# A change to a kernel

A Trainium2 kernel in Tile. Each change is traced through the code before it is run; then its result is given, and at the end why.

## The inputs

From the reference program:

~~~python
D_MODEL = 1024
BATCH = 1
SEQ = 256
DEPTH = 2
N_HEADS = 16
HEAD_DIM = D_MODEL // N_HEADS
MOBA_BLOCK = 256
MOBA_TOPK = 3
Q_CHUNK = 32
ROPE_THETA = 10000.0
RWKV_HEAD = 64
RWKV_HEADS = D_MODEL // RWKV_HEAD
DECAY_LORA = 64
AAA_LORA = 64
GATE_LORA = 128
LNX_EPS = 64e-5
D_FF = ((8 * D_MODEL // 3 + 127) // 128) * 128
CONV_WIDTH = 3
N_MIXERS = 2
N_ATTN_LAYERS = (DEPTH + N_MIXERS - 1) // N_MIXERS
N_RWKV_LAYERS = DEPTH // N_MIXERS
RMS_EPS = 1e-6
kernel_name = 'moba_rwkv7_convffn_hybrid'
_first_inputs = setup_inputs
_narrow_inputs = setup_inputs
~~~

The reference program's inputs, by name, type and shape:

~~~text
x: float32 [1, 256, 1024]
norm_mix: float32 [2, 1024]
norm_ffn: float32 [2, 1024]
norm_final: float32 [1024]
attn_w_qkv: float32 [1, 1024, 3072]
attn_w_o: float32 [1, 1024, 1024]
rwkv_mu: float32 [1, 6, 1024]
rwkv_w_rkv: float32 [1, 3, 1024, 1024]
rwkv_w0: float32 [1, 1024]
rwkv_w1: float32 [1, 1024, 64]
rwkv_w2: float32 [1, 64, 1024]
rwkv_a0: float32 [1, 1024]
rwkv_a1: float32 [1, 1024, 64]
rwkv_a2: float32 [1, 64, 1024]
rwkv_g1: float32 [1, 1024, 128]
rwkv_g2: float32 [1, 128, 1024]
rwkv_k_k: float32 [1, 1024]
rwkv_k_a: float32 [1, 1024]
rwkv_r_k: float32 [1, 16, 64]
rwkv_lnx_w: float32 [1, 1024]
rwkv_lnx_b: float32 [1, 1024]
rwkv_w_o: float32 [1, 1024, 1024]
ffn_w_gate: float32 [2, 1024, 2816]
ffn_w_up: float32 [2, 1024, 2816]
ffn_conv_w: float32 [2, 3, 2816]
ffn_conv_b: float32 [2, 2816]
ffn_w_down: float32 [2, 2816, 1024]
~~~

## The kernel

This version passes the check below. Parts that the changes do not touch are left out, as marked.

~~~python
import math
from contextlib import ExitStack, nullcontext
from itertools import chain
import concourse.bass as bass
import concourse.tile as tile
from concourse import mybir
F32 = mybir.dt.float32
F32R = mybir.dt.float32r
I32 = mybir.dt.int32
AF = mybir.ActivationFunctionType
OP = mybir.AluOpType
AX = mybir.AxisListType.X
S, D, H, N, FF = 256, 1024, 16, 64, 2816
KT, FT, C = D // 128, FF // 128, 128
NB = 17
RMS_EPS, LNX_EPS = 1e-6, 64e-5
DEC = math.exp(-0.5)
NEG = -1e30
VEC = {}
_o = 0
for _n, _w in (("mix0", 8), ("mix1", 8), ("ffn0", 8), ("ffn1", 8), ("final", 8), ("mu", 48), ("w0", 8), ("a0", 8),
               ("k_k", 8), ("k_a", 8), ("r_k", 8), ("lnx_w", 8), ("lnx_b", 8), ("cw0", 66), ("cw1", 66),
# ... lines 23 to 25 left out
NVEC = _o
CON = {}
# ... lines 28 to 32 left out
NCON = _o
class Ring:
    def __init__(self, tl, n, width):
        self.tl, self.n, self.w, self.i = tl, n, width, 0
    def next(self):
        i = self.i % self.n
        self.i += 1
        return self.tl[:, i * self.w:(i + 1) * self.w]
def weave(gens, *others):
    gens, others, live = list(gens), list(others), []
    while gens or live or others:
        if gens:
            live.append(gens.pop(0))
        for group in (live, others):
            for g in list(group):
                try:
                    next(g)
                except StopIteration:
                    group.remove(g)
class Trunk:
    def __init__(self, ctx, tc, a):
        self.tc, self.nc, self.a = tc, tc.nc, a
        nc = self.nc
        pool = lambda n, b, **k: ctx.enter_context(tc.tile_pool(name=n, bufs=b, **k))
        self.cst = pool("cst", 1)
        self.rawp = pool("rawp", 4)
        self.wp = pool("wp", 4)
        self.bp = pool("bp", NB)
        self.wk = pool("wk", 2)
        self.psum = pool("psum", 4, space=bass.MemoryType.PSUM)
        self.h = self.cst.tile([128, KT, S], F32, name="h")
        self.con = self.cst.tile([128, NCON], F32, name="con")
        self.vec = self.cst.tile([128, NVEC], F32, name="vec")
        self.eps = self.cst.tile([128, 3], F32, name="eps")
        nc.vector.memset(self.eps[:, 0:1], RMS_EPS)
        nc.vector.memset(self.eps[:, 1:2], LNX_EPS)
    def table(self, func, after):
        self.nc.scalar.activation(self.eps[:, 2:3], after[:, 0:1], func, scale=0.0)
    def b(self, shape, dt=F32, name="b"):
        return self.bp.tile(shape, dt, name=name, tag="b")
    def acc(self, shape):
        return self.psum.tile(shape, F32, name="acc", tag="acc")
    def pt(self, shape):
        return self.psum.tile(shape, F32, name="pt", tag="pt", bufs=2)
    def pu(self, shape):
        return self.psum.tile(shape, F32, name="pu", tag="pu", bufs=2)
    def t1(self, name="t1"):
        return self.wk.tile([128, S], F32, name=name, tag="t1", bufs=4)
    def t2(self, name="t2"):
        return self.wk.tile([128, 2, S], F32, name=name, tag="t2", bufs=3)
    def v(self, name, i):
        o = VEC[name] + i
        return self.vec[:, o:o + 1]
    def c(self, name, lo=0, n=128):
        o = CON[name] + lo
        return self.con[:, o:o + n]
    def raw(self):
        return self.rawp.tile([128, 1024], F32, name="raw")
    def pieces(self, dram, n, own=0, after=False, fine=0):
        for i in range(n):
            raw = self.raw()
            t = (self.b if i >= n - own else self.wp.tile)([128, 2, 1024], F32R, name="whl")
            w = 512 if i < fine else 1024
            for o in range(0, 1024, w):
                r = raw[:, o:o + w]
                with self.tc.issue_after(self.dma.ins) if after else nullcontext():
                    self.dma = self.nc.sync.dma_start(r, dram[i // 2][:, i % 2 * 1024 + o:i % 2 * 1024 + o + w])
                self.split_act(t[:, 0, o:o + w], t[:, 1, o:o + w], r)
            yield t[:, 0], t[:, 1]
    def split_act(self, hi, lo, src):
        return self.nc.scalar.copy(hi, src), self.nc.vector.tensor_sub(lo, src, hi.bitcast(F32))
    def mm3(self, out, lh, ll, rh, rl, start, stop):
        mm = self.nc.tensor.matmul
        mm(out, lhsT=lh, rhs=rh, start=start, stop=False, skip_group_check=True)
        mm(out, lhsT=lh, rhs=rl, start=False, stop=False, skip_group_check=True)
        mm(out, lhsT=ll, rhs=rh, start=False, stop=stop, skip_group_check=True)
    def begin(self, gname, split=True, tok=False):
        self.g, self.tok = gname, tok
        self.ss = self.wk.tile([128, S], F32, name="ss")
        self.xhi = self.xlo = None
        if split:
            self.xhi = self.b([128, KT, S], F32R, "xhi")
            self.xlo = self.b([128, KT, S], F32R, "xlo")
        self.hg = self.b([128, KT, S], name="hg") if gname == "final" else None
    def finish(self, kt):
        nc, h = self.nc, self.h[:, kt]
        if self.xhi is not None:
            g = self.v(self.g, kt)
            nc.scalar.activation(self.xhi[:, kt], h, AF.Identity, scale=g)
            nc.vector.scalar_tensor_tensor(self.xlo[:, kt], h, g, self.xhi[:, kt].bitcast(F32),
                                           op0=OP.mult, op1=OP.subtract)
        if kt == 0:
            nc.scalar.activation(self.ss, h, AF.Square)
        elif kt < 7 or self.tok:
            sq = self.t1("sq")
            nc.scalar.activation(sq, h, AF.Square)
            nc.vector.tensor_add(self.ss, self.ss, sq)
        else:
            self.s7 = self.wk.tile([128, S], F32, name="s7", bufs=1)
            nc.scalar.activation(self.s7, h, AF.Square)
        if self.hg is not None:
            nc.scalar.activation(self.hg[:, kt], h, AF.Copy, scale=self.v(self.g, kt))
    def rstd_tok(self):
        nc = self.nc
        ps = self.pt([128, 2])
        part = [self.ss] if self.tok else [self.ss, self.s7]
        for t in range(2):
            for i, z in enumerate(part):
                nc.tensor.matmul(ps[:, t:t + 1], lhsT=z[:, t * 128:t * 128 + 128], rhs=self.c("mean", 0, 1),
                                 start=t == i == 0, stop=i == len(part) - 1, skip_group_check=True)
        r = self.wk.tile([128, 2], F32, name="rtok")
        nc.scalar.activation(r, ps, AF.Sqrt, bias=self.eps[:, 0:1])
        nc.vector.reciprocal(r, r)
        return r
    def rstd(self):
        r = self.rstd_tok()
        ps = self.pt([128, S])
        for t in range(2):
            self.nc.tensor.transpose(ps[:, t * 128:t * 128 + 128], r[:, t:t + 1].to_broadcast([128, 128]),
                                     self.c("ident"))
        return ps
    def out_proj(self, w, gname, split=True):
        nc = self.nc
        ps = []
        late = []
        for kt in range(KT):
            z = yield
# ... lines 160 to 186 left out
        for lo, n in ((0, 1), (1, 1), (2, 2), (4, 2), (6, 2)):
# ... lines 188 to 193 left out
    def attention(self, nxt="ffn0"):
        nc = self.nc
        xhi, xlo = self.xhi, self.xlo
        V = self.b([128, 2, D], name="V")
# ... lines 198 to 204 left out
        def unit(g, t):
# ... lines 206 to 217 left out
            if rt is None:
                rt = self.rstd_tok()
                self.table(AF.Exp, rt)
                cs = self.wk.tile([128, 2, 2, 64], F32, name="cs", bufs=1)
# ... lines 222 to 247 left out
        def soft(j):
# ... lines 249 to 258 left out
            st = self.wk.tile([128, 4, 2, 2], F32, name="st", bufs=4)
# ... lines 260 to 278 left out
            if j == H // 2 - 1:
                self.table(AF.Sqrt, p[:, 1])
        def mix(kt):
            po = self.pu([128, S])
            for e in range(2):
                hd, o = 2 * kt + e, slice(64 * e, 64 * e + 64)
                vv = slice(hd * 64, hd * 64 + 64)
                p = ptb[hd // 5][:, hd % 5]
                nc.tensor.matmul(po[o], lhsT=V[:, 0, vv], rhs=p[:, :256], start=True, stop=False,
                                 skip_group_check=True)
                nc.tensor.matmul(po[o, 128:], lhsT=V[:, 1, vv], rhs=p[:, 256:], start=False, stop=True,
                                 skip_group_check=True)
            self.split_act(oh[:, kt], ol[:, kt], po)
            return oh[:, kt], ol[:, kt]
        units = chain.from_iterable(unit(g, t) for g, t in ((1, 0), (1, 1), (0, 2), (1, 2)))
        for _ in chain(unit(0, 0), unit(0, 1)):
            pass
        z = []
        def early():
            for _ in range(13):
                yield
            for kt in range(4):
                z.append(mix(kt))
                yield
        oh = self.b([128, KT, S], F32R, "oh")
        ol = self.b([128, KT, S], F32R, "ol")
        weave(chain.from_iterable((soft(j), iter(())) for j in range(H // 2)), units, early())
        wo = self.out_proj(self.pieces(self.a["wo0"], KT, own=4), nxt)
        next(wo)
        for kt in range(KT):
            if kt >= 4:
                z.append(mix(kt))
            wo.send(z[kt])
    def ffn(self, l, nxt, split=True, ahead=iter(())):
        nc = self.nc
        xhi, xlo = self.xhi, self.xlo
        rs = self.wk.tile([128, S], F32, name="rs", bufs=1)
        nc.scalar.copy(rs, self.rstd())
        gb = self.b([128, 3, 2, S + 2], name="gb")
        nc.gpsimd.memset(gb[:, :, :, 0:2], 0.0)
        tmp = Ring(self.b([128, 2048], name="ftmp"), 8, 256)
        hh = [(self.b([128, 8, S], F32R, "hh"), self.b([128, 8, S], F32R, "hl")) for _ in range(3)]
        w = self.pieces(self.a[f"wgu{l}"], 2 * FT)
        for f in range(FT):
            ps = self.acc([128, 2, S])
            for u in range(2):
                hi, lo = next(w)
                for kt in range(KT):
                    k = slice(kt * 128, kt * 128 + 128)
                    self.mm3(ps[:, u], hi[:, k], lo[:, k], xhi[:, kt], xlo[:, kt], kt == 0, kt == 7)
            g = gb[:, f % 3]
            nc.vector.tensor_mul(g[:, :, 2:], ps, rs[:, None, :].to_broadcast([128, 2, S]))
            cw = lambda i: self.v(f"cw{l}", f * 3 + i)
            t = tmp.next()
            nc.scalar.activation(t, g[:, 0, 2:], AF.Identity, scale=cw(2), bias=self.v(f"cb{l}", f))
            nc.vector.scalar_tensor_tensor(t, g[:, 0, 1:S + 1], cw(1), t, op0=OP.mult, op1=OP.add)
            nc.vector.scalar_tensor_tensor(t, g[:, 0, 0:S], cw(0), t, op0=OP.mult, op1=OP.add)
            nc.scalar.activation(t, t, AF.Silu)
            nc.vector.tensor_mul(t, t, g[:, 1, 2:])
            self.split_act(hh[f // 8][0][:, f % 8], hh[f // 8][1][:, f % 8], t)
        self.table(AF.Sqrt, t)
        self.begin(nxt, split)
        w = self.pieces(self.a[f"wd{l}"], FT)
        blk = 0
        for fo in range(KT):
            ps = self.acc([128, S])
            for f in range(FT):
                if blk % 8 == 0:
                    hi, lo = next(w)
                    if blk >= 56 and blk % 16 == 8:
                        next(ahead, None)
                k = slice(blk % 8 * 128, blk % 8 * 128 + 128)
                blk += 1
                self.mm3(ps, hi[:, k], lo[:, k], hh[f // 8][0][:, f % 8], hh[f // 8][1][:, f % 8],
                         f == 0, f == FT - 1)
            nc.vector.tensor_add(self.h[:, fo], self.h[:, fo], ps)
            self.finish(fo)
    def keys_ahead(self):
        for w in self.pieces(self.a["wk"], KT, own=KT, after=True):
            self.ahead.append(w)
            yield
    def rwkv(self, nxt="ffn1"):
        nc, a, tc = self.nc, self.a, self.tc
        mm = nc.tensor.matmul
        ident, sel = self.c("ident"), self.c("sel", 0, 2)
        headr = self.wk.tile([128, 128], F32R, name="headr", bufs=1)
        nc.gpsimd.tensor_copy(headr, self.c("head"))
        wk = self.ahead
        l1 = self.b([128, 2, KT, 128], name="l1")
        nc.sync.dma_start(l1[:, 0], a["w1a1"])
        nc.sync.dma_start(l1[:, 1], a["g1"])
        l1m = self.b([128, KT, 128], name="l1m")
        for o, n in ((0, 1), (64, 4)):
            m = self.vec[:, VEC["mu"] + n * 8:VEC["mu"] + n * 8 + 8, None]
            nc.vector.tensor_mul(l1m[:, :, o:o + 64], l1[:, 0, :, o:o + 64], m.to_broadcast([128, KT, 64]))
        omk = self.wk.tile([128, KT], F32, name="omk", bufs=1)
        nc.vector.tensor_scalar(omk, self.vec[:, VEC["k_a"]:VEC["k_a"] + KT], -1.0, 1.0, op0=OP.mult, op1=OP.add)
        rs = self.rstd()
        self.table(AF.Sigmoid, rs)
        xn = self.b([128, KT, S + 1], name="xn")
        nc.gpsimd.memset(xn[:, :, 0:1], 0.0)
        xx = self.b([128, KT, S], name="xx")
        def mix(dst, n, kt):
            return nc.vector.scalar_tensor_tensor(dst, xx[:, kt], self.v("mu", n * 8 + kt), xn[:, kt, 1:],
                                                  op0=OP.mult, op1=OP.add)
        def hilo():
            return self.b([128, KT, S], F32R, "mhi"), self.b([128, KT, S], F32R, "mlo")
        def mix2(x, n, kt):
            t = self.t1("mx")
            return mix(t, n, kt), *self.split_act(x[0][:, kt], x[1][:, kt], t)
        pwa, pg = self.pt([128, S]), self.pu([128, S])
        def lora(kt):
            nc.vector.scalar_tensor_tensor(xn[:, kt, 1:], self.h[:, kt], self.v("mix1", kt), rs,
                                           op0=OP.mult, op1=OP.mult)
            nc.vector.tensor_sub(xx[:, kt], xn[:, kt, :S], xn[:, kt, 1:])
            mm(pwa, lhsT=l1[:, 0, kt], rhs=xn[:, kt, 1:], start=kt == 0, stop=False)
            t = self.t1("mx")
            mix(t, 5, kt)
            mm(pwa, lhsT=l1m[:, kt], rhs=xx[:, kt], start=False, stop=kt == 7)
            mm(pg, lhsT=l1[:, 1, kt], rhs=t, start=kt == 0, stop=kt == 7)
        xk = hilo()
        pk = []
        def key(fo, kts):
            f = slice(fo * 128, fo * 128 + 128)
            for kt in kts:
                self.mm3(pk[fo // 2][:, fo % 2], wk[kt][0][:, f], wk[kt][1][:, f], xk[0][:, kt], xk[1][:, kt],
                         kt == 0 and fo % 2 == 0, kt == 7)
        KK = self.b([128, KT, S], name="KK")
        A = self.b([128, KT, S], name="A")
        cm = self.b([128, KT, 2, C + 1], name="cm")
        nc.gpsimd.memset(cm[:, :, :, 0:1], 0.0)
        KE = self.b([128, KT, S], name="KE")
        E2 = self.b([128, KT, 2, C], name="E2")
        E1, E2f = cm, E2.rearrange("p k c t -> p k (c t)")
        Bh, Kt, Kh = A, KK, KE
        xv = hilo()
        l2 = self.b([128, 2, D], name="l2")
        nc.sync.dma_start(l2[:, 0], a["w2a2"])
        nc.sync.dma_start(l2[:, 1], a["g2"])
        lt = self.wk.tile([128, S], F32, name="lt", bufs=1)
        gt = self.wk.tile([128, S], F32, name="gt", bufs=1)
        mid = self.wk.tile([128, KT, 2], F32, name="mid", bufs=1)
        fac = self.wk.tile([128, KT], F32, name="fac", bufs=1)
        two = [slice(2 * p, 2 * p + 2) for p in range(4)]
        def rates(p):
            pw, pa = self.pt([128, 2, S]), self.pu([128, 2, S])
            for e in range(2):
                f = slice((2 * p + e) * 128, (2 * p + e) * 128 + 128)
                mm(pw[:, e], lhsT=l2[:64, 0, f], rhs=lt[:64], start=True, stop=True)
                mm(pa[:, e], lhsT=l2[64:, 0, f], rhs=lt[64:], start=True, stop=True)
            sg = [self.t1("sg") for _ in range(2)]
            for e in range(2):
                fo = 2 * p + e
                nc.scalar.activation(sg[e], pw[:, e], AF.Sigmoid, bias=self.v("w0", fo))
                nc.scalar.activation(A[:, fo], pa[:, e], AF.Sigmoid, bias=self.v("a0", fo))
            return sg
        def decays(p, sg):
            j = two[p]
            for e in range(2):
                fo = 2 * p + e
                for c in range(2):
                    nc.vector.tensor_tensor_scan(cm[:, fo, c, 1:], self.c("ones"), sg[e][:, c * C:c * C + C], 0.0,
                                                 op0=OP.mult, op1=OP.add)
                nc.scalar.activation(KE[:, fo], A[:, fo], AF.Identity, scale=self.v("k_a", fo),
                                     bias=omk[:, fo:fo + 1])
            nc.vector.tensor_copy(mid[:, j], cm[:, j, :, C // 2])
            nc.vector.tensor_sub(cm[:, j], cm[:, j], mid[:, j, :, None].to_broadcast([128, 2, 2, C + 1]))
            nc.vector.tensor_add(fac[:, j], cm[:, j, 0, C], mid[:, j, 1])
        def powers(p):
            j = two[p]
            nc.scalar.activation(E2[:, j], cm[:, j, :, 1:], AF.Exp, scale=DEC)
            nc.scalar.activation(cm[:, j], cm[:, j], AF.Exp, scale=-DEC)
        def rated(p):
            nc.vector.tensor_mul(A[:, two[p]], A[:, two[p]], E2f[:, two[p]])
        def sums(dst, x):
            for e in range(2):
                for tt in range(2):
                    mm(dst[:, tt, 2 * e:2 * e + 2], lhsT=x[:, e, tt * 128:tt * 128 + 128], rhs=sel,
                       start=True, stop=True, skip_group_check=True)
        def spread(ps, r):
            for e in range(4):
                for tt in range(2):
                    mm(ps[e % 2 * 64:e % 2 * 64 + 64, e // 2, tt * 128:tt * 128 + 128],
                       lhsT=r[:, tt, e:e + 1].to_broadcast([128, 64]), rhs=ident, start=True, stop=True,
                       skip_group_check=True)
        sqs, rns = {}, {}
        def square_keys(p):
            nc.scalar.copy(KK[:, two[p]], pk[p])
            sqs[p] = self.t2("sq")
            for e in range(2):
                fo = 2 * p + e
                nc.scalar.activation(sqs[p][:, e], KK[:, fo], AF.Square, scale=self.v("k_k", fo))
        def key_norms(p):
            pn = self.pt([128, 2, 4])
            sums(pn, sqs[p])
            rns[p] = self.wk.tile([128, 2, 4], F32, name="rn")
            nc.scalar.activation(rns[p], pn, AF.Sqrt)
        def rates_of_keys(p):
            nc.vector.tensor_mul(KE[:, two[p]], KE[:, two[p]], KK[:, two[p]])
        def inverse_norms(p):
            nc.vector.tensor_scalar(rns[p], rns[p], 1e-12, None, op0=OP.max)
            nc.vector.reciprocal(rns[p], rns[p])
        def directions(p):
            j = two[p]
            ps = self.pu([128, 2, S])
            spread(ps, rns[p])
            for e in range(2):
                fo = 2 * p + e
                nc.vector.scalar_tensor_tensor(KK[:, fo], KK[:, fo], self.v("k_k", fo), ps[:, e],
                                               op0=OP.mult, op1=OP.mult)
            nc.vector.tensor_mul(A[:, j], A[:, j], KK[:, j])
            kk = KK[:, j].rearrange("p k (c t) -> p k c t", c=2)
            nc.vector.tensor_mul(kk, kk, E1[:, j, :, :C])
        def prod(dst, mask, x, y, q, new):
            ps = [n([128, 4, 128]) for n in new]
            for i in range(4):
                j, t = 2 * q + i // 2, slice(i % 2 * C, i % 2 * C + C)
                for e in range(2):
                    o = slice(64 * e, 64 * e + 64)
                    mm(ps[e][:, i], lhsT=x[o, j, t], rhs=y[o, j, t], start=True, stop=True)
            for e in range(2):
                if mask is None:
                    nc.scalar.copy(dst[e], ps[e])
                else:
                    m = self.c(mask).bitcast(I32)[:, None, :].to_broadcast([128, 4, 128])
                    nc.vector.copy_predicated(dst[e], m, ps[e])
        def at(k, c):
            return k // 4 * 8 + k % 2 * 4 + k // 2 % 2 * 2 + c
        def four(x, q):
            return [x[q // 2][:, i:i + 4] for i in (q % 2 * 8, q % 2 * 8 + 4)]
        def square(zero=True):
            t = [self.b([128, 16, 128], name="sqr") for _ in range(2)]
            if zero:
                for z in t:
                    nc.gpsimd.memset(z, 0.0)
            return t
        TT = square(False)
        VB = self.b([128, 2, D], name="VB")
        vps = {}
        def values(i):
            w, kp = i // 4, i % 4
            if kp == 0:
                vps[w] = [self.acc([128, 512]) for _ in range(2)]
            hi, lo = wvs[i]
            for k2 in range(2):
                kt = 2 * kp + k2
                f = slice(k2 * 512, k2 * 512 + 512)
                for tt in range(2):
                    x = slice(tt * 128, tt * 128 + 128)
                    self.mm3(vps[w][tt], xv[0][:, kt, x], xv[1][:, kt, x], hi[:, f], lo[:, f], kt == 0, kt == 7)
            if kp == 3:
                for tt in range(2):
                    nc.scalar.copy(VB[:, tt, w * 512:w * 512 + 512], vps[w][tt])
        def half(kt):
            if kt == 0:
                pk.extend(self.acc([128, 2, S]) for _ in range(4))
            for fo in range(KT):
                key(fo, (kt,))
        wv, wvs = self.pieces(a["wv"], KT), []
        rest = range(4, KT)
        def order():
            for kt in range(7):
                lora(kt)
            mix2(xk, 2, 0)
            lora(7)
            half(0)
            nc.scalar.activation(lt[:64], pwa[:64], AF.Tanh)
            nc.scalar.copy(lt[64:], pwa[64:])
            nc.scalar.activation(gt, pg, AF.Sigmoid)
            mix2(xk, 2, 1)
            s0 = rates(0)
            half(1)
            mix2(xk, 2, 2)
            decays(0, s0)
            s1 = rates(1)
            half(2)
            mix2(xk, 2, 3)
            decays(1, s1)
            s2 = rates(2)
            half(3)
            mix2(xk, 2, 4)
            mix2(xk, 2, 5)
            mix2(xk, 2, 6)
            mix2(xk, 2, 7)
            decays(2, s2)
            s3 = rates(3)
            decays(3, s3)
            self.table(AF.Exp, A[:, 7])
            for p in range(4):
                powers(p)
            nc.scalar.activation(fac, fac, AF.Exp, scale=-DEC)
            self.table(AF.Sqrt, fac)
            for kt in range(4):
                mix2(xv, 3, kt)
            wvs.append(next(wv))
            for p in range(4):
                rated(p)
            key(0, rest)
            key(1, rest)
            square_keys(0)
            key(2, rest)
            mix2(xv, 3, 4)
            rates_of_keys(0)
            key_norms(0)
            mix2(xv, 3, 5)
            inverse_norms(0)
            key(3, rest)
            square_keys(1)
            directions(0)
            key(4, rest)
            rates_of_keys(1)
            key_norms(1)
            mix2(xv, 3, 6)
            inverse_norms(1)
            prod(four(TT, 0), None, Bh, Kt, 0, (self.pt, self.pu))
            key(5, rest)
            square_keys(2)
            directions(1)
            key(6, rest)
            rates_of_keys(2)
            key_norms(2)
            mix2(xv, 3, 7)
            inverse_norms(2)
            prod(four(TT, 1), None, Bh, Kt, 1, (self.pt, self.pu))
            key(7, rest)
            square_keys(3)
            directions(2)
            wvs.append(next(wv))
            values(0)
            rates_of_keys(3)
            key_norms(3)
            inverse_norms(3)
            prod(four(TT, 2), None, Bh, Kt, 2, (self.pt, self.pu))
            directions(3)
            wvs.append(next(wv))
            values(1)
            wvs.append(next(wv))
            prod(four(TT, 3), None, Bh, Kt, 3, (self.pt, self.pu))
        with tc.manual_schedule(engines={mybir.EngineType.PE, mybir.EngineType.DVE, mybir.EngineType.Activation}):
            order()
        G = self.b([128, KT, S], name="G")
        for p in range(4):
            ps = self.pu([128, 2, S])
            for e in range(2):
                fo = 2 * p + e
                mm(ps[:, e], lhsT=l2[:, 1, fo * 128:fo * 128 + 128], rhs=gt, start=True, stop=True)
            nc.scalar.copy(G[:, 2 * p:2 * p + 2], ps)
        for i in range(2, KT):
            if i > 3:
                wvs.append(next(wv))
            values(i)
        xr = self.b([128, KT, S], name="xr")
        for kt in range(KT):
            mix(xr[:, kt], 0, kt)
        GX = self.b([128, 2, 32, 32], name="GX")
        tm = self.wp.tile([128, 2, 1024], F32, name="whl")[:, 0]
        X = GX[:, 1]
        nc.gpsimd.memset(X, 0.0)
        nc.gpsimd.memset(X.rearrange("p a b -> p (a b)")[:, 0:1024:33], 1.0)
        tg = tm.rearrange("p (a b) -> p a b", b=32)
        for q in range(4):
            r = slice(32 * q, 32 * q + 32)
            nc.scalar.copy(tg[r, :, :16], TT[0][r, :, r].rearrange("p h t -> p t h"))
            nc.vector.tensor_copy(tg[r, :, 16:], TT[1][r, :, r].rearrange("p h t -> p t h"))
        nc.vector.transpose(GX[:, 0], tg)
        for j in range(31):
            n, m = 31 - j, j + 1
            t = tm[:, :n * m].rearrange("p (a b) -> p a b", b=m)
            nc.vector.tensor_mul(t, GX[:, 0, j + 1:, j:j + 1].to_broadcast([128, n, m]),
                                 X[:, j:j + 1, :m].to_broadcast([128, n, m]))
            last = nc.vector.tensor_sub(X[:, j + 1:, :m], X[:, j + 1:, :m], t)
        Rt = self.b([128, KT, 2, C], name="Rt")
        Rtf = Rt.rearrange("p k c t -> p k (c t)")
        nc.gpsimd.memset(Rt[:, :, :, 0:1], 0.0)
        def state():
            PN = self.b([128, 32, 64], name="PN")
            nc.gpsimd.memset(PN, 0.0)
            DT = square()
            for r, o in ((slice(0, 96), 0), (slice(32, 64), 32)):
# ... lines 658 to 660 left out
            for q in range(4):
                r = slice(32 * q, 32 * q + 32)
                nc.scalar.copy(DT[0][r, :, r].rearrange("p h t -> p t h"), td[r, :, :16])
                nc.vector.tensor_copy(DT[1][r, :, r].rearrange("p h t -> p t h"), td[r, :, 16:])
            def corner32(i):
                z = self.pt([128, 16, 32])
                zs = self.t2("zs").rearrange("p a (b c) -> p (a b) c", c=32)
                for hc in range(16):
                    for b0 in (0, 64):
                        r0, r1 = slice(b0, b0 + 32), slice(b0 + 32, b0 + 64)
                        mm(z[r1, hc], lhsT=TT[i][r0, hc, r1], rhs=PN[r0, 16 * i + hc, :32], start=True, stop=True,
                           skip_group_check=True)
                for b0 in (0, 64):
                    r1 = slice(b0 + 32, b0 + 64)
                    nc.scalar.copy(zs[r1], z[r1])
                yield
                q = self.pu([128, 16, 32])
                for hc in range(16):
                    for b0 in (0, 64):
# ... lines 680 to 688 left out
            def corner64(g):
                i, g8 = g // 2, g % 2 * 8
                z = self.pt([128, 8, 64])
                zs = self.t2("zs").rearrange("p a (b c) -> p (a b) c", c=64)
                for k in range(8):
# ... lines 694 to 703 left out
            V = self.b([128, 2, D], name="V")
            for tt in range(2):
                for w in range(2):
                    f = slice(w * 512, w * 512 + 512)
                    v = VB[:, tt, f].rearrange("p (h v) -> p h v", v=64)
                    m = self.wk.tile([128, 8], F32, name="vm")
# ... lines 710 to 718 left out
            XS = self.b([128, 2, D], name="XS")
            def mv(q):
                m = [mt.next().rearrange("p (a b) -> p a b", a=4) for _ in range(2)]
                prod(m, "lt", Kh, Kt, q, (self.pt, self.pu))
                yield
                ps = self.pt([128, 2, 4, 64])
                for k in range(4):
                    hs = slice((4 * q + k) * 64, (4 * q + k) * 64 + 64)
                    for c in range(2):
                        mm(ps[:, c, k], lhsT=m[k % 2][:, k // 2 * 2 + c], rhs=V[:, c, hs], start=True, stop=True)
                nc.scalar.copy(XS[:, :, 256 * q:256 * q + 256], ps.rearrange("p c e v -> p c (e v)"))
            weave(mv(q) for q in range(4))
            BK = self.b([128, 2, D], name="BK")
# ... lines 732 to 737 left out
            U = XS
            S1 = self.wk.tile([128, 8, 64], F32, name="S1", bufs=1)
            def solve(c, q):
                ps = self.pt([128, 8, 64])
                for k in range(8):
                    hd = 8 * q + k
                    mm(ps[:, k], lhsT=DT[q][:, at(k, c)], rhs=XS[:, c, hd * 64:hd * 64 + 64], start=True, stop=True)
                nc.scalar.mul(U[:, c, q * 512:q * 512 + 512], ps.rearrange("p a b -> p (a b)"), -1.0)
# ... lines 746 to 778 left out
            RK = square()
            for q in range(4):
                prod(four(RK, q), "le", Kh, Rtf, q, (self.acc, self.acc))
            VT = self.b([128, KT, S], name="VT")
            bon = VT
            for p in range(4):
                j = slice(2 * p, 2 * p + 2)
                ps = self.acc([128, 2, S])
                for e in range(2):
                    fo = 2 * p + e
                    for tt in range(2):
                        nc.tensor.transpose(ps[:, e, tt * 128:tt * 128 + 128], VB[:, tt, fo * 128:fo * 128 + 128], ident)
                nc.scalar.copy(VT[:, j], ps)
                t = self.t2("rk")
                for e in range(2):
# ... lines 794 to 796 left out
                th, tl = (self.wk.tile([128, 2, S], F32R, name=n, tag="t2", bufs=3) for n in ("rkh", "rkl"))
                self.split_act(th, tl, t)
                ps = self.acc([128, 2, S])
                mm(ps, lhsT=headr, rhs=th, start=True, stop=False)
                mm(ps, lhsT=headr, rhs=tl, start=False, stop=True)
                nc.vector.tensor_mul(bon[:, j], VT[:, j], ps)
                for fo in (2 * p, 2 * p + 1):
# ... lines 804 to 806 left out
            RB = square()
            for q in range(4):
                prod(four(RB, q), "le", Bh, Rtf, q, (self.acc, self.acc))
            py = [self.acc([128, 2, S]) for _ in range(4)]
            def outs(b):
                for jj in range(2):
                    for c in range(2):
                        for e in range(2):
                            j = 2 * b + jj
                            hd = 2 * j + e
                            yield (j, c, slice(64 * e, 64 * e + 64), slice(hd * 64, hd * 64 + 64), at(hd % 8, c),
                                   py[b][64 * e:64 * e + 64, jj, c * C:c * C + C], jj == c == 0)
            for b in range(4):
                for j, c, o, hs, i, y, first in outs(b):
                    mm(y, lhsT=V[:, c, hs], rhs=RK[b // 2][:, i], start=first, stop=False, skip_group_check=True)
            for b in range(4):
                for j, c, o, hs, i, y, first in outs(b):
                    if c:
                        mm(y, lhsT=S1[o, j], rhs=Rtf[o, j, C:], start=False, stop=False, skip_group_check=True)
            wo = self.out_proj(self.pieces(a["wo1"], KT, own=4), nxt)
            next(wo)
            YC = self.b([128, KT, S], name="YC")
            zh, zl = self.b([128, KT, S], F32R, "zh"), self.b([128, KT, S], F32R, "zl")
            def norm(b):
                for j, c, o, hs, i, y, _ in outs(b):
                    mm(y, lhsT=U[:, c, hs], rhs=RB[b // 2][:, i], start=False, stop=True, skip_group_check=True)
                j = slice(2 * b, 2 * b + 2)
                y = YC[:, j]
                sq = self.t2("sq")
                nc.scalar.activation(sq, py[b], AF.Square)
                nc.scalar.copy(y, py[b])
                yield
                pv = self.pt([128, 2, 4])
                sums(pv, sq)
                rn = self.wk.tile([128, 2, 4], F32, name="rn4")
                nc.scalar.activation(rn, pv, AF.Sqrt, scale=1.0 / N, bias=self.eps[:, 1:2])
                nc.vector.reciprocal(rn, rn)
                yield
                ps = self.pu([128, 2, S])
                spread(ps, rn)
                nc.vector.tensor_mul(y, y, ps)
                nc.vector.tensor_mul(y, y, G[:, j])
                nc.vector.tensor_add(y, y, bon[:, j])
                self.split_act(zh[:, j], zl[:, j], y)
            weave(norm(b) for b in range(4))
            for j in range(8):
                wo.send((zh[:, j], zl[:, j]))
        with tc.issue_after(last.ins):
            state()
    def final(self):
        nc = self.nc
        rs = self.rstd()
        for lo, n in ((0, 2), (2, 2), (4, 2), (6, 1), (7, 1)):
            o = self.hg[:, lo:lo + n]
            nc.vector.tensor_mul(o, o, rs[:, None, :].to_broadcast([128, n, S]))
            nc.sync.dma_start(self.a["out"][:, lo:lo + n], o)
def trunk(tc, a):
    with ExitStack() as ctx:
        t = Trunk(ctx, tc, a)
        t.start()
        t.attention()
        t.ahead = []
        t.ffn(0, "mix1", split=False, ahead=t.keys_ahead())
        t.rwkv()
        t.ffn(1, "final", split=False)
        t.final()
def pack(x, norm_mix, norm_ffn, norm_final, attn_w_qkv, attn_w_o, rwkv_mu, rwkv_w_rkv, rwkv_w0, rwkv_w1, rwkv_w2,
# ... lines 874 to 876 left out
    A = np.asarray
    ca = lambda z: np.ascontiguousarray(z)
    col = lambda z: A(z).reshape(-1, 128).T
    kp = lambda w: A(w).reshape(-1, 128, A(w).shape[-1]).transpose(1, 0, 2)
    out = {"x": ca(A(x)[0].T.reshape(KT, 128, S).transpose(1, 0, 2))}
    def stationary(w):
        n = A(w).shape[1] // 128
        return A(w).reshape(-1, 128, n, 128).transpose(2, 1, 0, 3)
    def stream(w):
        t = stationary(w)
        return ca(t.reshape(-1, 2, 128, 1024).transpose(0, 2, 1, 3).reshape(-1, 128, 2048))
    def moving(w):
        n = A(w).shape[1] // 512
        return ca(A(w).reshape(2, 4, 128, n, 512).transpose(3, 0, 2, 1, 4).reshape(2 * n, 128, 2048))
    wq = moving(A(attn_w_qkv)[0]).reshape(3, 2, 2, 128, 2048)
    out["wqkv"] = ca(np.stack([wq[t, g] for t, g in ((0, 0), (1, 0), (0, 1), (1, 1), (2, 0), (2, 1))])
# ... lines 893 to 895 left out
    rkv = A(rwkv_w_rkv)[0]
    out["wr"], out["wk"], out["wv"] = stream(rkv[0]), rows(rkv[1]), moving(rkv[2])
    for l in range(2):
        gu = np.stack([stationary(A(ffn_w_gate)[l]), stationary(A(ffn_w_up)[l])], 2)
        out[f"wgu{l}"] = ca(gu.reshape(FT, 128, 2048))
        d = stationary(A(ffn_w_down)[l]).transpose(1, 0, 2, 3).reshape(128, FT // 2, 2048)
        out[f"wd{l}"] = ca(d.transpose(1, 0, 2))
    out["w1a1"] = ca(np.concatenate([kp(A(rwkv_w1)[0]), kp(A(rwkv_a1)[0])], 2))
    out["g1"] = ca(kp(A(rwkv_g1)[0]))
    out["w2a2"] = ca(np.concatenate([A(rwkv_w2)[0], A(rwkv_a2)[0]], 0))
    out["g2"] = ca(A(rwkv_g2)[0])
# ... lines 907 to 913 left out
    i = np.arange(128)
    head = (i[:, None] // 64 == i[None] // 64).astype(f)
    ident = np.eye(128, dtype=f)
    sel = (i[:, None] // 64 == np.arange(2)[None]).astype(f)
# ... lines 918 to 926 left out
def kernel(**inputs):
# ... lines 928 to 932 left out
    a = {n: nc.dram_tensor(n, z.shape, mybir.dt.from_np(z.dtype), kind="ExternalInput").ap()
         for n, z in arrays.items()}
    a["out"] = nc.dram_tensor("out", (128, KT, S), F32, kind="ExternalOutput").ap()
# ... lines 936 to 941 left out
~~~

## The check

Each version is built for the chip and then run in the instruction-level simulator with its race detector on. The run must end, and the outputs must be finite and agree with the reference within bounds. A version can fail by a data race, a semaphore race, a deadlock, NaN or inf, wrong values, a read of memory that it has not written, or a refusal by the build. The simulator fills memory that was never written with NaN and refuses most reads of bytes that still belong to an earlier tile. Tile gives a tile its slot at its first write; tiles of one tag take their slots in the order in which the code first writes them, while other ready work may be reordered; a deadlock over slots is found when the kernel is built. The race detector takes semaphore waits and drains, with what follows from them, as order. Queue order serves between TensorE's matmuls and transposes, except in the row-tile case below; on another engine it does not order a compute instruction's write after an earlier compute instruction's read, whatever the distance. It also counts as data races, when nothing orders them, two engines on one PSUM bank and 32-partition quadrant, reads included; two matmuls from different row tiles of one tiling mode into one bank and quadrant; and two Pool instructions in which different Q7 cores both read or both write the same 16 partitions, the cores being counted from each operand's start partition. A wait on an engine's compute instruction covers its earlier compute instructions. Most reads of SBUF or PSUM bytes last written under another tensor's name are refused, padding included.

## Change 1, to the kernel above

~~~diff
--- before.py
+++ after.py
@@ -77,7 +77,7 @@
     def pu(self, shape):
         return self.psum.tile(shape, F32, name="pu", tag="pu", bufs=2)
     def t1(self, name="t1"):
-        return self.wk.tile([128, S], F32, name=name, tag="t1", bufs=4)
+        return self.wk.tile([128, S], F32, name=name, tag="t1", bufs=6)
     def t2(self, name="t2"):
         return self.wk.tile([128, 2, S], F32, name=name, tag="t2", bufs=3)
     def v(self, name, i):
@@ -88,10 +88,10 @@
         return self.con[:, o:o + n]
     def raw(self):
         return self.rawp.tile([128, 1024], F32, name="raw")
-    def pieces(self, dram, n, own=0, after=False, fine=0):
+    def pieces(self, dram, n, own=0, lead=0, after=False, fine=0):
         for i in range(n):
             raw = self.raw()
-            t = (self.b if i >= n - own else self.wp.tile)([128, 2, 1024], F32R, name="whl")
+            t = (self.b if i >= n - own or i < lead else self.wp.tile)([128, 2, 1024], F32R, name="whl")
             w = 512 if i < fine else 1024
             for o in range(0, 1024, w):
                 r = raw[:, o:o + w]
@@ -345,7 +345,7 @@
             for f in range(FT):
                 if blk % 8 == 0:
                     hi, lo = next(w)
-                    if blk >= 56 and blk % 16 == 8:
+                    if blk % 16 == 8 and blk >= 16:
                         next(ahead, None)
                 k = slice(blk % 8 * 128, blk % 8 * 128 + 128)
                 blk += 1
@@ -354,9 +354,12 @@
             nc.vector.tensor_add(self.h[:, fo], self.h[:, fo], ps)
             self.finish(fo)
     def keys_ahead(self):
+        self.wvs, self.wv = [], self.pieces(self.a["wv"], KT, lead=1, after=True)
         for w in self.pieces(self.a["wk"], KT, own=KT, after=True):
             self.ahead.append(w)
             yield
+        self.wvs.append(next(self.wv))
+        yield
     def rwkv(self, nxt="ffn1"):
         nc, a, tc = self.nc, self.a, self.tc
         mm = nc.tensor.matmul
@@ -406,7 +409,6 @@
         KK = self.b([128, KT, S], name="KK")
         A = self.b([128, KT, S], name="A")
         cm = self.b([128, KT, 2, C + 1], name="cm")
-        nc.gpsimd.memset(cm[:, :, :, 0:1], 0.0)
         KE = self.b([128, KT, S], name="KE")
         E2 = self.b([128, KT, 2, C], name="E2")
         E1, E2f = cm, E2.rearrange("p k c t -> p k (c t)")
@@ -515,18 +517,19 @@
         TT = square(False)
         VB = self.b([128, 2, D], name="VB")
         vps = {}
-        def values(i):
+        def values(i, h):
             w, kp = i // 4, i % 4
-            if kp == 0:
+            if kp == 0 and h == 0:
                 vps[w] = [self.acc([128, 512]) for _ in range(2)]
+            while len(wvs) <= i:
+                wvs.append(next(wv))
             hi, lo = wvs[i]
-            for k2 in range(2):
-                kt = 2 * kp + k2
-                f = slice(k2 * 512, k2 * 512 + 512)
-                for tt in range(2):
-                    x = slice(tt * 128, tt * 128 + 128)
-                    self.mm3(vps[w][tt], xv[0][:, kt, x], xv[1][:, kt, x], hi[:, f], lo[:, f], kt == 0, kt == 7)
-            if kp == 3:
+            kt = 2 * kp + h
+            f = slice(h * 512, h * 512 + 512)
+            for tt in range(2):
+                x = slice(tt * 128, tt * 128 + 128)
+                self.mm3(vps[w][tt], xv[0][:, kt, x], xv[1][:, kt, x], hi[:, f], lo[:, f], kt == 0, kt == 7)
+            if kt == 7:
                 for tt in range(2):
                     nc.scalar.copy(VB[:, tt, w * 512:w * 512 + 512], vps[w][tt])
         def half(kt):
@@ -534,88 +537,110 @@
                 pk.extend(self.acc([128, 2, S]) for _ in range(4))
             for fo in range(KT):
                 key(fo, (kt,))
-        wv, wvs = self.pieces(a["wv"], KT), []
+        pend = []
+        def mix_a(x, n, kt):
+            t = self.t1("mx")
+            mix(t, n, kt)
+            nc.scalar.copy(x[0][:, kt], t)
+            pend.append((x, kt, t))
+        def mix_b():
+            x, kt, t = pend.pop(0)
+            nc.vector.tensor_sub(x[1][:, kt], t, x[0][:, kt].bitcast(F32))
+        def mixes(x, n, kts):
+            for kt in kts:
+                mix_a(x, n, kt)
+                while len(pend) > 1:
+                    mix_b()
+        wv, wvs = self.wv, self.wvs
         rest = range(4, KT)
         def order():
             for kt in range(7):
                 lora(kt)
-            mix2(xk, 2, 0)
+                if kt == 5:
+                    mix_a(xk, 2, 0)
+            mix_b()
             lora(7)
-            half(0)
             nc.scalar.activation(lt[:64], pwa[:64], AF.Tanh)
             nc.scalar.copy(lt[64:], pwa[64:])
             nc.scalar.activation(gt, pg, AF.Sigmoid)
-            mix2(xk, 2, 1)
+            half(0)
+            mixes(xk, 2, (1, 2, 3, 4))
+            nc.vector.memset(cm[:, :, :, 0:1], 0.0)
             s0 = rates(0)
+            s1 = rates(1)
             half(1)
-            mix2(xk, 2, 2)
+            mixes(xk, 2, (5,))
             decays(0, s0)
-            s1 = rates(1)
+            mixes(xk, 2, (6,))
+            decays(1, s1)
+            mixes(xk, 2, (7,))
+            mix_b()
+            s2 = rates(2)
+            s3 = rates(3)
             half(2)
-            mix2(xk, 2, 3)
-            decays(1, s1)
-            s2 = rates(2)
             half(3)
-            mix2(xk, 2, 4)
-            mix2(xk, 2, 5)
-            mix2(xk, 2, 6)
-            mix2(xk, 2, 7)
             decays(2, s2)
-            s3 = rates(3)
             decays(3, s3)
             self.table(AF.Exp, A[:, 7])
             for p in range(4):
                 powers(p)
             nc.scalar.activation(fac, fac, AF.Exp, scale=-DEC)
             self.table(AF.Sqrt, fac)
-            for kt in range(4):
-                mix2(xv, 3, kt)
-            wvs.append(next(wv))
-            for p in range(4):
-                rated(p)
             key(0, rest)
             key(1, rest)
             square_keys(0)
+            rated(0)
+            mixes(xv, 3, (0, 1))
+            rates_of_keys(0)
             key(2, rest)
-            mix2(xv, 3, 4)
-            rates_of_keys(0)
-            key_norms(0)
-            mix2(xv, 3, 5)
-            inverse_norms(0)
             key(3, rest)
             square_keys(1)
+            key_norms(0)
+            rated(1)
+            inverse_norms(0)
+            key(4, rest)
             directions(0)
-            key(4, rest)
+            key(5, rest)
+            square_keys(2)
             rates_of_keys(1)
             key_norms(1)
-            mix2(xv, 3, 6)
             inverse_norms(1)
-            prod(four(TT, 0), None, Bh, Kt, 0, (self.pt, self.pu))
-            key(5, rest)
-            square_keys(2)
+            key(6, rest)
+            mixes(xv, 3, (2,))
             directions(1)
-            key(6, rest)
-            rates_of_keys(2)
-            key_norms(2)
-            mix2(xv, 3, 7)
-            inverse_norms(2)
-            prod(four(TT, 1), None, Bh, Kt, 1, (self.pt, self.pu))
             key(7, rest)
             square_keys(3)
+            rates_of_keys(2)
+            rated(2)
+            key_norms(2)
+            inverse_norms(2)
+            mixes(xv, 3, (3,))
+            mix_b()
+            prod(four(TT, 0), None, Bh, Kt, 0, (self.pt, self.pu))
+            values(0, 0)
             directions(2)
-            wvs.append(next(wv))
-            values(0)
             rates_of_keys(3)
+            rated(3)
             key_norms(3)
             inverse_norms(3)
+            mixes(xv, 3, (4,))
+            prod(four(TT, 1), None, Bh, Kt, 1, (self.pt, self.pu))
+            values(0, 1)
+            directions(3)
+            mixes(xv, 3, (5,))
             prod(four(TT, 2), None, Bh, Kt, 2, (self.pt, self.pu))
-            directions(3)
-            wvs.append(next(wv))
-            values(1)
-            wvs.append(next(wv))
+            values(1, 0)
+            mixes(xv, 3, (6, 7))
+            mix_b()
             prod(four(TT, 3), None, Bh, Kt, 3, (self.pt, self.pu))
         with tc.manual_schedule(engines={mybir.EngineType.PE, mybir.EngineType.DVE, mybir.EngineType.Activation}):
             order()
+        gate = self.wk.tile([128, 3], F32, name="gate", bufs=1)
+        ends = (nc.gpsimd.tensor_copy(gate[:, 0:1], KK[:, 6, 0:1]), nc.scalar.copy(gate[:, 1:2], TT[1][:, 0, 0:1]),
+                nc.vector.tensor_copy(gate[:, 2:3], rns[3][:, 0, 0:1]))
+        late = ExitStack()
+        for x in ends:
+            late.enter_context(tc.issue_after(x.ins))
         G = self.b([128, KT, S], name="G")
         for p in range(4):
             ps = self.pu([128, 2, S])
@@ -623,10 +648,8 @@
                 fo = 2 * p + e
                 mm(ps[:, e], lhsT=l2[:, 1, fo * 128:fo * 128 + 128], rhs=gt, start=True, stop=True)
             nc.scalar.copy(G[:, 2 * p:2 * p + 2], ps)
-        for i in range(2, KT):
-            if i > 3:
-                wvs.append(next(wv))
-            values(i)
+        for i in range(3, 2 * KT):
+            values(i // 2, i % 2)
         xr = self.b([128, KT, S], name="xr")
         for kt in range(KT):
             mix(xr[:, kt], 0, kt)
@@ -851,7 +874,7 @@
             weave(norm(b) for b in range(4))
             for j in range(8):
                 wo.send((zh[:, j], zl[:, j]))
-        with tc.issue_after(last.ins):
+        with late, tc.issue_after(last.ins):
             state()
     def final(self):
         nc = self.nc
~~~

### Trace

1. Hunks in order.
- `t1`: 4 to 6 slots, 1 KiB each per partition.
- `pieces`: new `lead`; piece `i < lead` takes tag "b" instead of `wp`.
- `ffn`: the `next(ahead)` condition starts earlier.
- `keys_ahead`: creates `self.wv`, loads wv piece 0 after the eight wk pieces.
- The gpsimd memset of `cm[..., 0:1]` moves into `order()`, on VectorE.
- `values(i, h)`: one `kt` per call, lazy `next(wv)`; tag "acc".
- `mix_a`, `mix_b`, `mixes`: split of `mix2`, holding a "t1" tile in `pend`.
- `order()` reordered.
- `gate` tile, three copies, `late` with three `issue_after` contexts.
- Remaining `values` loop; `with late, ...`.

2. SBUF growth. Tag "b" is 17 slots; the largest tile is `cm`, 8·2·129·4 = 8256 B (`gb` 6192, `xn` 8224), so 140352 B. `wp` 4·8192 = 32768, `rawp` 4·4096 = 16384, `h` 8192. In `wk`: `ss` 2048, t1 6144, t2 6144, `s7`, `rs`, `lt`, `gt` 1024 each, `S1` 2048, `headr` 512, `cs` 1024, small tiles under 1 KiB. That is about 197.7 KB plus 23 KB, near 220 KB before `con` and `vec`. The Trainium skill, page SBUF — State Buffer, gives 224 KiB active (229376 B) and about 208 KiB (212992 B) after the DMA scratch. The old total is only 2 KiB lower and builds, so 212992 is not the limit in force. `NCON`, `NVEC` and the tiles of the partly left-out functions are not printed; the total cannot be formed. The growth is 2048 B plus `gate`; an overflow remains possible.

3. `ahead` timing. `blk` at the test runs over multiples of 8 up to 168. `blk % 16 == 8 and blk >= 16` gives 24, 40, 56, ..., 168: ten calls. Calls 1–8 load wk pieces, call 9 (blk 152) loads wv piece 0, call 10 ends the generator. `self.wv` and `self.wvs` exist before `rwkv`. For `ffn(1)` `ahead` is empty.

4. Tag "b" during the down projection. Does it overflow? Live: six `hh` tiles, eight wk pieces, one wv piece: 15. `xhi`, `xlo`, `gb`, `ftmp` end with the first loop; `begin("mix1", False)` takes none. 15 ≤ 17. `raw` slots free after each split.

5. Tag "b" in `order()`, by first write. wk 8, wv0: 9; `l1` 10, `l1m` 11, `xn` 12, `xx` 13, `xk` hi and lo 15, `l2` 16 (its DMA precedes `order()` in code). `l1`, `l1m` end at `lora(7)`: 14. `cm` memset 15, `A` (`rates(0)`) 16, `KE` (`decays(0)`) 17. The memset now stands after `lora(7)`, so it gets a free slot.

6. The next new "b" tile is `E2`, in `powers(0)`: `activation(E2[:, j], cm[:, j, :, 1:], AF.Exp, ...)`. Which of the 17 can be released by then? `xn`, `xx` live to `xr`; `xk` to `key(7, rest)`; `l2` to `G`; `cm`, `A`, `KE` stay; wv0 until `values(0, 1)`. wk pieces: `wk[kt]` is read by `key(fo, (kt,))`. `half(0..3)` are the last readers of `wk[0..3]`, since `rest = range(4, 8)`. `half(0)` precedes the memset, so the count of step 5 was one too high, and `half(1)` to `half(3)` free three more before `powers`. Corrected: after `half(3)`, live are wk4–7 (4), wv0, `xn`, `xx`, `xk` 2, `l2`, `cm`, `A`, `KE`: 13. `E2` 14, `KK` 15, `xv` 17.

7. `TT` needs two more, the first at `prod(..., 0)` and the second at `prod(..., 2)`. The first call now follows `key(7, rest)`, which frees wk4–7 and `xk`: 11 live, then 12; wv0 is freed at `values(0, 1)`, before the second, so it stays 12. After `order()`: `VB`, `G`, `xr`, `GX` with wv0 and `l2` freed: at most 16. No slot cycle here.

8. Tag "t1", six slots. At `rates(0)`, `pend` holds kt 4: one tile. `s0`, `s1`: four more, 5. `mixes((5,))` takes the sixth, then `mix_b` frees kt 4. `decays(0)` frees two; kt 6 and kt 7 fit; the closing `mix_b` empties `pend`. `s2`, `s3`: four. Around `lora`: `mix_a` at kt 5 holds one while `lora(6)` takes one. Peak 6 of 6, and every release depends on earlier code.

9. Writes before reads of `xk`, `xv`. `mix_a(xk,2,0)` reads `xx[:,0]`, written in `lora(0)`; lo 0 is written before `half(0)`. `mixes(1..4)` writes lo 1–3, serving `half(1..3)`; lo 4 at `(5,)`, lo 5 at `(6,)`, lo 6 at `(7,)`, lo 7 at `mix_b()`, all before `key(0, rest)`. For `xv`: lo 0 at `(0,1)`, lo 1 at `(2,)`, lo 2 and 3 at `(3,)` plus `mix_b`. `values(0,0)`, `(0,1)`, `(1,0)` read kt 0, 1, 2. lo 4 to 7 are complete before the loop from i = 3 (kt 3) to i = 15 (`values(7,1)`: w 1, kt 7). Each (w, kt) occurs once, in rising kt.

10. In-place chains per pair p. Needed: `rates` → `decays` (reads `A` as rate) → `powers` → `rated`; `square_keys` → `rates_of_keys` (raw `KK`) → `directions` (overwrites `KK`). p0: square, rated, rates_of_keys, norms, inverse, directions. p1: square, rated, rates_of_keys, norms, inverse, directions(1). p2 and p3 run likewise, `rates_of_keys(3)` and `rated(3)` before `directions(3)`. `prod` q follows `directions(q)` for q = 0 to 3. The memset precedes `decays(0)`, whose `tensor_sub` reads column 0.

11. PSUM tags. "pt"/"pu", two slots each: `rs` and `pwa` hold "pt"; `rs` ends at `lora(7)`, `pwa` at the `lt` copies, before `rates(0)`. `rates(1)` takes the second slots; `rates(2)` waits on sigmoids earlier in ScalarE order. "acc": `pk[0..3]` fill four banks; `values(0,0)` needs two, after `square_keys(0..3)` have copied all out. `vps[1]` takes the other two. `key` keeps `start` only at `kt == 0 and fo % 2 == 0`; odd `fo` overwrites cleared bits, as the Trainium skill page PSUM — Partial Sum Buffer describes.

12. Small tags. `rn`, two slots: `rns[2]` follows `directions(0)`, `rns[3]` follows `directions(1)`. "t2", three slots: `sqs[3]` is written after `key_norms(0)` and `(1)` have consumed theirs. `wp`: wv1 inside `order()`, later pieces freed by `values` in turn.

13. `gate`. The three copies read SBUF only: `KK[:,6,0:1]` (written in `directions(3)`), `TT[1][:,0,0:1]` (`four(TT,2)`), `rns[3]`. The writes hit disjoint columns, dependencies tracked by Tile. GpSimd neighbours are memsets of other tiles; operands start at partition 0, so core k handles the same partitions throughout. The `late` edges point from later code back to earlier instructions on the same engine, so the edges alone add no cycle. The first "b" write afterwards finds free slots by step 7. Parts of `state` are left out and are not judged.

14. Weighing. No fault is certain on the printed lines. Possible ones, in order: SBUF overflow from the extra 2 KiB, then a slot deadlock from the `late` edges within unprinted code. The riskiest new access is the sixth "t1" tile at `mixes(xk, 2, (5,))`, closed by `bufs=6`. The forecast is a pass.

Verdict before the run: it passes the check (chance of passing: 69 in 100).

### Result

The version passed the check.

## Why change 1 passed

A near version deadlocked:

~~~text
DeadlockException: Deadlock detected!
Tile raw_4210 (needed by I-4212, InstDMACopy from kernel.py::99) is waiting for a slot of tag 'raw' (without tag= or offset=, a tile's tag is its name) of pool 'rawp' (bufs=4); all of that tag's slots are held by raw_4138, raw_4155, raw_4176, raw_4193.
Tile mlo_3502 (needed by I-3837, InstTensorTensor from kernel.py::549) is waiting for a slot of tag 'b' of pool 'bp' (bufs=17); all of that tag's slots are held by A_3497, E2_3500, KE_3499, KK_3496, cm_3498, l2_3503, mhi_3494, mhi_3501, mlo_3495, whl_3106, whl_3169, whl_3237, whl_3305, whl_3368, whl_3436, xn_3489, xx_3491.
[cut]
~~~

From that version to this one:

~~~diff
--- before.py
+++ after.py
@@ -355,11 +355,10 @@
             self.finish(fo)
     def keys_ahead(self):
-        self.wvs, self.wv = [], self.pieces(self.a["wv"], KT, lead=2, after=True)
+        self.wvs, self.wv = [], self.pieces(self.a["wv"], KT, lead=1, after=True)
         for w in self.pieces(self.a["wk"], KT, own=KT, after=True):
             self.ahead.append(w)
             yield
-        for _ in range(2):
-            self.wvs.append(next(self.wv))
-            yield
+        self.wvs.append(next(self.wv))
+        yield
     def rwkv(self, nxt="ffn1"):
         nc, a, tc = self.nc, self.a, self.tc
~~~

The tightest place is tag "b" (`bufs=17`) at the first write of `xv`'s low half, the `tensor_sub` of `mix_b` inside `mixes(xv, 3, (0, 1))`. The rule comes from the code and the message: a tile takes a slot at its first write, and an earlier tile keeps its slot until its last access. Live there are wk pieces 4–7, wv piece 0, `xn`, `xx`, both `xk`, `l2`, `cm`, `A`, `KE`, `E2`, `KK` and `xv` high. That is 16 tiles, and the low half takes the seventeenth slot. `lead=1` with a single `next(self.wv)` keeps this count.

With `lead=2` a second wv piece sits in "b". The message lists six `whl` holders (likely wk 4–7 and two wv pieces) and eleven others, so `mlo_3502`, needed by I-3837, is the eighteenth.

No holder can leave in time. The earliest releases, wk 4–7 and `xk`, need `key(7, rest)`. The printed part of the message names no cycle; the likely one runs through `manual_schedule`. `key(7, rest)` stands on TensorE behind `spread` of `directions(0)`, which reads `rns[0]` after `inverse_norms(0)`, and that stands on VectorE behind the blocked subtraction. The wait of `raw_4210` is likely downstream, because the `late` edges put its holders' splits behind the `gate` copies, which read tiles that `order()` writes after the blocked subtraction. Tile found this while building, so no program came out. The passing version on a chip: not run.

The trace in hindsight. Step 6 decided it: 13 live tiles after `half(3)`, then `E2`, `KK` and both `xv`, 17 of 17; step 7 placed `TT` after `key(7, rest)`. Step 5's counts from the `cm` memset on are false: it kept wk pieces live after their last reader. `half(0)` precedes the memset and `half(1)` precedes `decays(0)`, so in code order `cm`, `A` and `KE` bring the count to 14, 15 and 15, not 15, 16 and 17. Step 6 called this one too high, which holds for `cm` and `A` but is two at `KE`; its corrected 13 is right. Step 14 named "t1" (6 of 6) as the riskiest access and passed over the equally full tag "b", where the near version deadlocked. Step 2 could not form its total, since `NCON` and `NVEC` are left out, and its inference about the limit in force was a guess. Step 13 rested on assumed `issue_after` behaviour and on left-out parts of `state`. The pass settles both open doubts for the build: the space fits, and the `late` edges form no cycle.

To carry over. When a change prefetches a weight piece into a shared pool tag, count that tag's live tiles at each first write inside the manually ordered block. Where the count, the new tile included, exceeds `bufs`, check that the next release does not depend on an instruction queued behind that write on the same engine.
